# A change to a kernel

A Trainium2 kernel in raw Bass. Each change is traced through the code before it is run; then its result is given, and at the end why.

## The inputs

From the reference program:

~~~python
D_MODEL = 1024
BATCH = 1
SEQ = 256
DEPTH = 1
NSA_HEADS = 8
NSA_KV_GROUPS = 2
NSA_HPG = NSA_HEADS // NSA_KV_GROUPS
NSA_HEAD_DIM = 64
CMP_BLOCK = 32
CMP_STRIDE = 16
CMP_HIDDEN = 256
SLC_BLOCK = 64
SLC_COUNT = 16
WINDOW = 512
Q_BLOCK = 128
ROPE_THETA = 500000.0
ROPE_DIM = NSA_HEAD_DIM // 4
RET_HEADS = 4
RET_HEAD_DIM = 128
RET_CHUNK = 128
RET_ROT_BASE = 10000.0
MLP_HIDDEN = 4 * D_MODEL
NORM_EPS = 1e-6
NEG = -1e30
BIG = 1e30
NSA_Q_W = NSA_HEADS * NSA_HEAD_DIM
NSA_KV_W = NSA_KV_GROUPS * NSA_HEAD_DIM
RET_W = RET_HEADS * RET_HEAD_DIM
IN_SIZES = (NSA_Q_W, NSA_KV_W, NSA_KV_W, NSA_KV_W, NSA_KV_W, NSA_KV_W, NSA_KV_W, 3 * NSA_HEADS,
            RET_W, RET_W, RET_W, RET_W, D_MODEL, D_MODEL)
IN_WIDTH = sum(IN_SIZES)
MEM_LEN = 256
EPS = 1e-6
CHUNK = 64
SSD_D_INNER = D_MODEL
SSD_HEAD_DIM = 64
SSD_HEADS = SSD_D_INNER // SSD_HEAD_DIM
SSD_GROUPS = 2
SSD_STATE = 128
SSD_CONV = 4
SSD_CONV_CH = SSD_D_INNER + 2 * SSD_GROUPS * SSD_STATE
DT_MIN = 1e-3
def setup_inputs(seed=0):
    out = dict(first_inputs(seed))
    for name, value in second_inputs(seed + 1).items():
        if name != "x":
            out[name + "_2"] = value
    return out
def setup_inputs(seed=0):
    import zlib
    import numpy as np
    out = dict(_drawn_inputs(seed))
    spreads = {}
    factors = {'norm_mix': 2.808,
     'cmp_pos_k': 8.0,
     'cmp_pos_v': 2.811,
     'norm_mix_2': 2.838,
     'ssd_conv_b_2': 4.543,
     'ssd_norm_2': 5.445,
     'gla_b_a_2': 8.0,
     'gla_norm_2': 8.0,
     'norm_xattn_2': 8.0,
     'norm_mem_2': 8.0,
     'norm_ffn_2': 12.1,
     'norm_final_2': 8.011,
     'ssd_D_2': 8.0}
    for name, (base, spread) in spreads.items():
        noise = np.random.default_rng([zlib.crc32(name.encode()), seed]).standard_normal(out[name].shape)
        drawn = base * np.exp(spread * noise) if base else spread * noise
        out[name] = __import__('jax').numpy.asarray(drawn.astype(out[name].dtype))
    for name, factor in factors.items():
        out[name] = (out[name] * factor).astype(out[name].dtype)
    return out
~~~

## The kernel

This version passes the check below. Parts that the changes do not touch are left out, as marked.

~~~python
import math
from collections import deque, namedtuple
from contextlib import ExitStack
import numpy as np
import concourse.bass as bass
import concourse.mybir as mybir
F32 = mybir.dt.float32
F32R = mybir.dt.float32r
I32 = mybir.dt.int32
ALU = mybir.AluOpType
ACT = mybir.ActivationFunctionType
AX = mybir.AxisListType
P = 128
D = 1024
# ... lines 15 to 23 left out
            norm_ffn_2=8, conv_w=48, conv_b=12, gla_b=4, pe_k=16, pe_v=16)
ROWS = dict(norm_final=1024, norm_final_2=1024, ssd_dt_bias_2=16, ssd_A_log_2=16, ssd_D_2=16)
MIX, MLP, MIX2, MEM, XATTN, FFN = range(6)
SEMS = (
# ... lines 28 to 34 stand in the diff
    "pad", "conv_in", "conv", "silu", "gated", "Aexp", "dt", "soft_e", "soft_exp", "soft_sq", "soft", "a", "a_twice", "narrow", "sel", "cs_hi", "decays", "X", "Xd", "Xd_hi", "Xd_parts", "E",
    "y_sq", "y_sum", "y_rstd", "y_out", "yT_gain", "yT_hi", "yT", "la", "la_min", "la_ln", "bcum", "bexp", "qt", "kt",
    "klast", "khexp", "kh", "dec", "e2", "r", "o_sum", "o_rstd", "o_out", "oT2_hi", "oT2",
    "px_max", "px", "mk_hi", "mk_lo", "mv_hi", "qx_hi", "pxT_hi", "ox_hi", "last_row", "before", "last_sum", "out_act", "out_rows",
# ... lines 39 to 48 left out
    at, out = 0, {}
# ... lines 50 to 53 left out
def bc(v, axis, shape):
    return v.unsqueeze(axis).to_broadcast(shape)
# ... lines 56 to 61 left out
        self.tensor, self.at = tensor, at
# ... lines 63 to 66 left out
def build(nc, a, out):
    with ExitStack() as ctx:
        def sbuf(name, shape, dt=F32):
            return ctx.enter_context(nc.sbuf_tensor(name, shape, dt))
# ... lines 71 to 73 left out
        x, big = sbuf("x", [P, 2, D]), sbuf("big", [P, 2, D])
        w2k, w2v, wa2 = sbuf("w2k", [P, 2, 2, 64]), sbuf("w2v", [P, 2, 64]), sbuf("wa2", [80, 512])
        ident_, junk, half, ssq = sbuf("ident", [P, P]), sbuf("junk", [P, D]), sbuf("half", [P, 16]), sbuf("ssq", [P, 256])
        rows_rstd = sbuf("rows_rstd", [P, 256])
        final_col = sbuf("final_col", [P, 16])
# ... lines 79 to 82 left out
        psum = ctx.enter_context(nc.psum_tensor("ps", [P, 8, 512], F32))
        s = {n: ctx.enter_context(nc.semaphore("s_" + n)) for n in SEMS}
        landed = [ctx.enter_context(nc.semaphore(f"s_landed{i}")) for i in range(RAW)]
        taken = [ctx.enter_context(nc.semaphore(f"s_taken{b}")) for b in range(8)]
# ... lines 87 to 92 left out
        upper, after = const("upper"), const("after")
# ... lines 94 to 104 left out
        xT = pair(0, 8)
        norm_gain = {MIX: "norm_mix", MLP: "norm_mlp", MIX2: "norm_mix_2", MEM: "norm_mem_2",
                     XATTN: "norm_xattn_2", FFN: "norm_ffn_2"}
        sq_of = {MIX: 0, MLP: 1, MIX2: 2, MEM: 3, XATTN: 4, FFN: 5, "final": 6}
        sums = [[[stat(1) for _ in range(2)] for _ in range(2)] for _ in sq_of]
        rstd2 = [stat(2) for _ in sq_of]
        rstd = [[v[:, t:t + 1] for t in range(2)] for v in rstd2]
        zsums = [[stat(1) for _ in range(2)] for _ in range(2)]
        zsq, zboth, zrstd = ([stat(1) for _ in range(2)] for _ in range(3))
        mlp_rstd, x_scale, x_minus = stat(2), stat(2), stat(2)
        gain2 = final_col[:, 8:16]
# ... lines 116 to 222 left out
        tmpg = chunks(big[:, 0, :], 4)
# ... lines 224 to 232 left out
        pxT = [room_r[:, i:i + 2048].rearrange("p (h m n) -> p h m n", h=4, m=2) for i in (0, 2048)]
        oxT = pair(4096, 8)
        xm, xden = stat(8), stat(8)
# ... lines 236 to 243 stand in the diff
        def gives_back(i):
            return tiles[i - PARTS].release if i >= PARTS else 0
        def tensor(e):
            count, uses, fifo, seen = 0, [0] * 8, deque(range(8)), {}
            def need(sem, n):
                if seen.get(id(sem), 0) < n:
                    seen[id(sem)] = n
                    e.wait_ge(sem, n)
            def out_of(*names):
                for name in names:
                    need(taken[where[name].bank], where[name].use)
            def bank():
                b = fifo.popleft()
                uses[b] += 1
                if uses[b] > 1:
                    need(taken[b], uses[b] - 1)
# ... lines 260 to 273 left out
            def ends(inst, name, b):
                where[name] = Group(b, done(inst), uses[b])
# ... lines 276 to 331 left out
            def tm(name, w, c0, cn, hT, ready, ahead=False, first=0):
                K = w.shape[0] // P
# ... lines 334 to 370 left out
            def first_block(name, w):
                own, n = [bank(), bank()], 512
                def product(w_, k0, t, of, part, begins=False, ends_=False):
                    for k in range(k0, k0 + w_.k):
                        last = e.matmul(psum[:, own[t], :], xT[of][:, k, t * P:t * P + P], part[:, k - k0, :],
                                        start=begins and k == 0, stop=ends_ and k == 7)
# ... lines 377 to 395 stand in the diff
                    last = product(w1, 1, t, 0, w1.l)
# ... lines 397 to 406 stand in the diff
                need(s["lo"], w2.i + 1)
                for t in range(2):
                    last = product(w2, 2, t, 0, w2.l)
                w2.release = done(last)
                yield
                for k0 in (4, 6):
                    w_ = weight(w[k0 * P:(k0 + 2) * P, 0:n], 2, n)
                    need(s["hi"], w_.i + 1)
                    for t in range(2):
                        if k0 == 4:
                            need(s["xT_hi"], 3 + t)
# ... lines 418 to 422 left out
                    for t in range(2):
                        if k0 == 4:
                            need(s["xT"], 3 + t)
# ... lines 426 to 434 left out
            def narrow_in_strips():
                b = bank()
                need(s["narrow"], 32)
                out_of(*(("turn", MIX2, t, q) for t, q in BLOCKS))
                for k in range(8):
                    r = 32 * (k % 4)
                    last = e.matmul(psum[r:r + 32, b, 0:256], narrow[:, k, :], big[:, :, k * P:k * P + P],
# ... lines 442 to 463 left out
            def turn(name, ins):
                b = bank()
                need(s["ident"], 1)
                for i, v in enumerate(ins):
                    last = e.transpose(psum[0:v.shape[1], b, i * P:(i + 1) * P], v, ident)
                ends(last, name, b)
# ... lines 470 to 474 left out
            def spread_rstd(n, u):
                b = bank()
                need(s["spread"], n)
                for t in range(2):
                    last = e.transpose(psum[:, b, t * P:t * P + P], rows_rstd[:, t * P:t * P + P], ident)
                ends(last, ("spread", u), b)
# ... lines 481 to 502 left out
            def after_residual(u, name, first):
                units = lead(first, xT, x_ready(u))
# ... lines 505 to 510 left out
            def residual(u, name, gen):
                for n, _ in enumerate(gen):
# ... lines 513 to 518 left out
            def x_ready(u):
                return lambda k, t=1: need(s["xT"], 4 * u + (1 if k < 4 else 3) + t)
            def mixed_ready(u):
                return lambda k, t=1: need(s["mixT"], 4 * u + k // 2 + 1)
            def idle(n):
                zeros = junk[:, 0:P]
                for _ in range(n):
                    group(psum[:, fifo[0], 0:P], [(zeros, zeros)])
            need(s["zeros"], 1)
# ... lines 528 to 533 stand in the diff
            x_quarter(1)
            w_in = a["w_in"][0]
            units = first_block("qkv", w_in)
            next(units)
            for t in range(2):
                need(s[f"x{t}1"], 16)
                turn_x(MIX, t, 1)
            run(units)
            run(tm("qkv", w_in, 0, 1304, xT, x_ready(MIX), first=1))
            spread_rstd(2, MIX)
            fill = chain(*(tm(name, w_in, c0, 512, xT, x_ready(MIX), True)
                           for name, c0 in (("rq", 1304), ("rk", 1816), ("rg", 2840), ("rv", 2328))),
                         fm("sig", w_in, 3352, 2048, xT, x_ready(MIX)))
# ... lines 547 to 549 left out
            for t in range(2):
                turn(("qT", t), [two_heads(t, 2 * c) for c in range(4)])
# ... lines 552 to 569 left out
            turn("kT", [two_heads(t, at) for at in (KS, KW) for t in range(2)])
            need(s["again"], 1)
            for i, at in enumerate((KC, VC)):
                turn(("win", i), [two_heads(t, at + n) for n in range(2) for t in range(2)])
# ... lines 574 to 1025 left out
        def scalar(e):
# ... lines 1027 to 1033 left out
            def round_tile():
# ... lines 1035 to 1042 left out
                e.activation(t.h, t.raw, ACT.Copy).then_inc(s["hi"], 1)
# ... lines 1044 to 1062 left out
            def emptied(inst, name):
                inst.then_inc(taken[where[name].bank], 1)
            def out_of(name):
                e.wait_ge(taken[where[name].bank], where[name].use)
            def copy_out(dst, src, name, f=ACT.Copy, scale=None):
                full(name)
                emptied(e.activation(dst, src, f, scale=scaled(*scale) if scale else 1.0), name)
            nsum = 0
            def sum_of(v, t, q, u):
                nonlocal nsum
                if nsum >= 2:
                    e.wait_ge(s["sumsq"], nsum - 1)
                h = 512 * (nsum % 2)
                nsum += 1
                e.activation(junk[:, h:h + 512], v[:, t, 512 * q:512 * q + 512], ACT.Square, accum_out=sums[sq_of[u]][t][q],
                             scale=1 / 32).then_inc(s["sumsq"], 1)
            def rounds(u, q, eager=False, ts=(0, 1)):
                for t in ts:
                    name = ("turn", u, t, q)
# ... lines 1082 to 1084 left out
                    e.activation(dst_of[u][0][:, 4 * q:4 * q + 4, t * P:t * P + P],
                                 chunks(big[:, t, 512 * q:512 * q + 512], 4), ACT.Copy).then_inc(s["xT_hi"], 1)
            def mixed(u, sig):
                for q in range(4):
                    full((("second", u), q))
                    e.wait_ge(s["mix"], 4 * u + q + 1)
                    e.activation(mixT[u][0][:, 2 * q:2 * q + 2, :], sig[:, 8 + 2 * q:10 + 2 * q, :], ACT.Copy).then_inc(s["mix_hi"], 1)
            def residual(name, u):
                for q in range(2):
                    for t in range(2):
                        full((name, q, t))
                        if u == "final":
                            out_of((name, q, t))
                            sum_of(x, t, q, u)
                    if u != "final":
                        rounds(u, q, q == 1)
                        if q:
                            until(where["turn", u, 1, 1].at + 1)
# ... lines 1103 to 1111 left out
            for j in range(2):
                c = slice(256 * j, 256 * j + 256)
                e.dma_start(x[:, :, c], xin[:, :, c]).then_inc(s[f"x_quarter{j}"], 16)
            def scaled(u, t):
                if u == MIX2:
                    e.wait_ge(s["zrstd"], t + 1)
                    return zrstd[t]
# ... lines 1119 to 1126 stand in the diff
            quarter_rounded(1)
            round_tile()
            e.dma_start(cols[:, 8:], a["cols"][:, 8:]).then_inc(s["cols"], 16)
            round_tile()
            rounds(MIX, 1, True)
# ... lines 1132 to 1135 left out
            for q in range(2):
                sum_of(x, 0, q, MIX)
# ... lines 1138 to 1141 left out
            for q in range(2):
                sum_of(x, 1, q, MIX)
            def qkv_out(blk):
                for t in range(2):
# ... lines 1146 to 1154 left out
                    copy_out(o, v, ("qkv", blk, t), scale=(MIX, t))
            qkv_out(0)
            qkv_out(1)
            for i, (tab, red) in enumerate(((sin, tmp[2]), (cos, tmp[3]))):
# ... lines 1159 to 1161 left out
            def tm_out(dst, name, blocks, u, f=ACT.Copy):
                for blk in range(blocks):
                    for t in range(2):
# ... lines 1165 to 1167 left out
                        e.activation(dst[:, t, 512 * blk:512 * blk + 512], psum[:, g.bank, :], f,
                                     scale=scaled(u, t)).then_inc(taken[g.bank], 1)
            def projections():
                yield from tm_out(rq, "rq", 1, MIX)
                yield from tm_out(rk, "rk", 1, MIX)
                yield from tm_out(rg, "rg", 1, MIX, ACT.Silu)
                yield from tm_out(rv, "rv", 1, MIX)
# ... lines 1175 to 1194 left out
            e.activation(q_parts[0], qT, ACT.Copy).then_inc(s["qk_hi"], 1)
            out_of("kT")
            e.activation(k_parts[0], kT, ACT.Copy).then_inc(s["qk_hi"], 1)
# ... lines 1198 to 1219 left out
            def scores(p):
# ... lines 1221 to 1227 left out
                for g in range(2):
                    S = halves(psum[:, where["S", p, g].bank, 0:2 * nk])
                    for br in range(2):
                        n = 2 * g + br
                        inst = e.activation(probs_of(p)[:, g, br, :], S[:, br, :], ACT.Exp, bias=nmax[:, p, n:n + 1],
                                            scale=0.125, accum_out=psums[:, p, n:n + 1])
# ... lines 1234 to 1249 left out
            for p in range(8):
# ... lines 1251 to 1259 left out
                if p in (5, 7):
                    t = (p - 5) // 2
                    full(("retT", t))
                    e.activation(retT[0][:, :, t * P:t * P + P], chunks(psum[:, where["retT", t].bank, :], 4),
                                 ACT.Copy).then_inc(s["retT_hi"], 1)
                if p % 4 == 3:
                    t = p // 4
                    full(("O", t))
                    e.activation(nsaT[0][:, :, t * P:t * P + P], chunks(psum[:, where["O", t].bank, :], 4),
                                 ACT.Copy).then_inc(s["oT_hi"], 1)
# ... lines 1270 to 1277 left out
            def sums_rounded(u, q):
                if q in by_sums[u]:
                    n = nth_sums[u][q]
                    e.wait_ge(s["u_sums"], n + 1)
                    e.activation(us[n % 4][0], chunks(u_sums[n % 2], 4), ACT.Copy).then_inc(s["us_hi"], 1)
            def first_copied(u):
                full(("product", u, 1))
                e.activation(joined[:, 0, 256:512], psum[:, where["product", u, 1].bank, 256:512],
                             ACT.Copy).then_inc(s["first_product"], 1)
            def up(q):
# ... lines 1288 to 1299 left out
                e.activation(ups[q % 4][0], r, ACT.Copy).then_inc(s["up_hi"], 1)
# ... lines 1301 to 1306 left out
            for q in range(2):
                for t in range(2):
                    e.wait_ge(s["z"], 2 * q + t + 1)
                    c = slice(512 * q, 512 * q + 512)
                    e.activation(z_squares[:, t, c], z[:, t, c], ACT.Square, accum_out=zsums[t][q], scale=1 / 32).then_inc(s["zsq"], 1)
# ... lines 1312 to 1331 left out
            for t in range(2):
                e.wait_ge(s["zrstd"], t + 1)
                e.activation(x[:, t, :], z[:, t, :], ACT.Copy, scale=rstd[sq_of[MIX2]][t]).then_inc(s["y"], 1)
# ... lines 1335 to 1358 left out
            e.activation(cs, psum[:, where["cs"].bank, 0:256], ACT.Copy).then_inc(s["cs_hi"], 1)
# ... lines 1360 to 1362 left out
            def seg(q):
# ... lines 1364 to 1379 left out
                for t in range(2):
                    out_of(("seg", q, 1))
                    e.activation(E(t, q), E(t, q), ACT.Exp, scale=-1.0).then_inc(s["decays"], 1)
# ... lines 1383 to 1390 left out
            def y_out(t, g):
                full(("yT", t, g))
                e.wait_ge(s["yT_gain"], 2 * g + t + 1)
                e.activation(yT[0][:, 4 * g:4 * g + 4, t * P:t * P + P], chunks(xs[:, t, 512 * g:512 * g + 512], 4),
                             ACT.Copy).then_inc(s["yT_hi"], 1)
# ... lines 1396 to 1399 left out
            e.activation(CB_parts[0], CB[:, :, P:256], ACT.Copy).then_inc(s["Xd_hi"], 1)
            e.wait_ge(s["Xd"], 1)
            e.activation(Xd_parts[0], Xd, ACT.Copy).then_inc(s["Xd_hi"], 1)
# ... lines 1403 to 1418 left out
            e.activation(tmpg, bcum, ACT.Exp, scale=1 / 16).then_inc(s["bexp"], 1)
            e.activation(kt_, bcum, ACT.Exp, scale=-1 / 16).then_inc(s["bexp"], 1)
            until(where["la", 1].at + 5)
            e.wait_ge(s["klast"], 1)
            e.activation(kh, kh, ACT.Exp, scale=1 / 16).then_inc(s["khexp"], 1)
            e.activation(dec.unsqueeze(2), bcum.rearrange("p h (c n) -> p (h c) n", c=4)[:, :, 63:64], ACT.Exp,
                         scale=1 / 16).then_inc(s["dec"], 1)
# ... lines 1426 to 1432 left out
            def o_T(j):
# ... lines 1434 to 1436 left out
                e.activation(oT[0][:, c0:c0 + 4, t * P:t * P + P], chunks(gr[:, t, 512 * (j % 2):512 * (j % 2) + 512], 4),
                             ACT.Copy).then_inc(s["oT2_hi"], 1)
# ... lines 1439 to 1454 left out
            def projections3():
                for q in range(4):
# ... lines 1457 to 1459 left out
                    e.activation(mkT[0][:, 2 * q:2 * q + 2, :], mk[:, 2 * q:2 * q + 2, :], ACT.Copy).then_inc(s["mk_hi"], 1)
                for blk in range(2):
                    for t in range(2):
# ... lines 1463 to 1465 left out
                        e.activation(mv[0][:, t, 512 * blk:512 * blk + 512], psum[:, g.bank, :], ACT.Copy,
                                     scale=scaled(MEM, t)).then_inc(s["mv_hi"], 1)
            put_behind(projections3())
            for q in range(4):
                full(("qx", q))
                e.activation(qx[:, 2 * q:2 * q + 2, :], halves(psum[:, where["qx", q].bank, :]), ACT.Copy).then_inc(s["qx_hi"], 1)
            for h in range(4):
                full(("xS", h))
                e.wait_ge(s["px_max"], h + 1)
                for t in range(2):
                    inst = e.activation(px[:, t, h, :], psum[:, where["xS", h].bank, 256 * t:256 * t + 256], ACT.Exp,
                                        bias=xm[:, 2 * h + t:2 * h + t + 1], scale=x_scale[:, t:t + 1],
# ... lines 1478 to 1482 left out
            def px_T(h):
                full(("pxT", h))
                e.activation(pxT[0][:, h, :, :], halves(psum[:, where["pxT", h].bank, :]), ACT.Copy).then_inc(s["pxT_hi"], 1)
            px_T(0)
            px_T(1)
            for h in range(4):
# ... lines 1489 to 1491 left out
                e.activation(oxT[0][:, 2 * h:2 * h + 2, :], halves(psum[:, where["ox", h].bank, :]),
                             ACT.Copy).then_inc(s["ox_hi"], 1)
            residual("xo", FFN)
            until(where["spread", FFN].at)
            for q in range(11):
# ... lines 1497 to 1506 left out
                e.activation(ups[q % 4][0], tmps[q % 4], ACT.Copy).then_inc(s["up_hi"], 1)
# ... lines 1508 to 1511 left out
            for q, t in ((0, 0), (0, 1), (1, 0)):
                full((name, q, t))
                out_of((name, q, t))
                sum_of(x, t, q, "final")
            full((name, 1, 1))
            out_of((name, 1, 1))
            e.wait_ge(s["sumsq"], nsum - 1)
            e.activation(junk[:, 512:768], x[:, 1, 512:768], ACT.Square, accum_out=sums[sq_of["final"]][1][1],
                         scale=1 / 32).then_inc(s["sumsq"], 1)
# ... lines 1521 to 1536 stand in the diff
            lo, steps, behind, behind_at = 0, 0, iter(()), NEVER
            def step(inst):
                nonlocal steps
# ... lines 1540 to 1543 left out
            def rest_of_tile():
# ... lines 1545 to 1549 left out
                e.tensor_tensor(t.l, t.raw, t.h.bitcast(F32), ALU.subtract).then_inc(s["lo"], 1)
# ... lines 1551 to 1569 left out
            def emptied(inst, name):
                inst.then_inc(taken[where[name].bank], 1)
            def out_of(name):
                e.wait_ge(taken[where[name].bank], where[name].use)
            def bank_of(name):
                return psum[:, where[name].bank, :]
            def tt(o, i0, i1, op):
                return e.tensor_tensor(o, i0, i1, op)
            def ts(o, i, s1, op0, s2=None, op1=None):
                return e.tensor_scalar(o, i, s1, s2, op0) if op1 is None else e.tensor_scalar(o, i, s1, s2, op0, op1)
            def stt(o, i, sc, i1, op0, op1):
                return e.scalar_tensor_tensor(out=o, in0=i, scalar=sc, in1=i1, op0=op0, op1=op1)
            def rest(src, dst, hi_sem, n, done_sem):
                e.wait_ge(s[hi_sem], n)
                tt(dst[1], src, dst[0].bitcast(F32), ALU.subtract).then_inc(s[done_sem], 1)
# ... lines 1585 to 1598 left out
            def join(u, factor):
# ... lines 1600 to 1609 left out
                stt(x[:, 0, 0:512], joined[:, 0, :], factor[0], x[:, 0, 0:512], ALU.mult, ALU.add).then_inc(s["joined"], 1)
                settle()
                out_of(("product", u, 1))
                stt(x[:, 1, 0:512], joined[:, 1, :], factor[1], x[:, 1, 0:512], ALU.mult, ALU.add).then_inc(s["joined"], 1)
# ... lines 1614 to 1629 left out
            def residual(name, u, factor=None, factor_in=None, n=0):
                late = u == MIX2
                def add(q, t):
                    c = slice(512 * q, 512 * q + 512)
                    e.wait_ge(s["pe"], where[name, q, t].at)
                    if factor is None:
                        inst = tt(x[:, t, c], bank_of((name, q, t)), x[:, t, c], ALU.add)
                    else:
                        e.wait_ge(s[factor_in], n + t + 1)
                        inst = stt(x[:, t, c], bank_of((name, q, t)), factor[:, t:t + 1], x[:, t, c], ALU.mult, ALU.add)
                    emptied(inst, (name, q, t))
# ... lines 1641 to 1652 left out
                for t in range(2):
                    if not late:
                        until(where["tail", u].at if u != "final" else where[name, 1, t].at)
# ... lines 1656 to 1660 left out
                if u == MIX2:
                    e.wait_ge(s["rows"], 80)
                    for q in range(2):
                        for t in range(2):
                            c = slice(512 * q, 512 * q + 512)
                            tt(z[:, t, c], x[:, t, c], row("norm_final")[:, c], ALU.mult).then_inc(s["z"], 1)
            def spread(u):
                name = ("spread", u)
                full(name)
                emptied(e.tensor_copy(rows_rstd[:, :], bank_of(name)[:, 0:256]), name)
# ... lines 1671 to 1679 left out
            def gated(u, sig):
                for q in range(4):
# ... lines 1682 to 1686 left out
                    emptied(tt(g, halves(bank_of(name)), g, ALU.mult), name)
            def mixed(u, sig):
                until(where[("first", u), 3].at + 1)
                for q in range(4):
                    g, f, name = sig[:, 8 + 2 * q:10 + 2 * q, :], sig[:, 2 * q:2 * q + 2, :], (("second", u), q)
                    full(name)
                    e.wait_ge(s["gates"], 8 * u + q + 5)
                    emptied(tt(g, halves(bank_of(name)), g, ALU.mult), name)
                    out_of(name)
                    tt(g, g, f, ALU.add).then_inc(s["mix"], 1)
# ... lines 1697 to 1713 stand in the diff
            rests(MIX, 1)
            C1 = 6.28125
            C2 = float(np.float32(np.round((2 * math.pi - C1) * 2.0 ** 18) / 2.0 ** 18))
# ... lines 1717 to 1724 left out
            for t in range(2):
                step(ts(ang[:, t, :], const("inv"), posf[:, t:t + 1], ALU.mult))
            for i, quarter in enumerate((0.0, 0.25)):
                turns, red = (tmp[n][:, 0:144].rearrange("p (t f) -> p t f", t=2) for n in (i, 2 + i))
                settle()
                step(ts(turns, ang, 1 / (2 * math.pi), ALU.mult, quarter, ALU.add))
                settle()
                step(ts(turns, turns, MAGIC, ALU.add))
                settle()
                step(ts(turns, turns, MAGIC, ALU.subtract))
                settle()
                step(stt(red, turns, -C1, ang, ALU.mult, ALU.add))
                settle()
                step(stt(red, turns, -C2, red, ALU.mult, ALU.add))
                settle()
                step(stt(red, turns, -C3, red, ALU.mult, ALU.add))
                if quarter:
                    settle()
                    step(ts(red, red, math.pi / 2, ALU.add))
                settle()
                ts(red, red, TOP, ALU.min, -TOP, ALU.max).then_inc(s["red"], 1)
                until(where["qkv", 0, 1].at + 2)
            rotated = {"q_rot": 0, "r_rot": 0}
            def rotate(o1, o2, i1, i2, c, sn, shape, sem, tmp=tmp):
                n = int(np.prod(shape[1:]))
                names = " ".join("abc"[:len(shape) - 1])
                v = [y[:, 0:n].rearrange(f"p ({names}) -> p {names}", **dict(zip("abc", shape[1:]))) for y in tmp]
                if rotated[sem]:
                    e.wait_ge(s[sem], rotated[sem])
                rotated[sem] += 2
# ... lines 1755 to 1759 left out
                tt(o1, v[0], v[1], ALU.subtract).then_inc(s[sem], 1)
                tt(o2, v[2], v[3], ALU.add).then_inc(s[sem], 1)
# ... lines 1762 to 1793 left out
            for i, pe_col in enumerate(("pe_k", "pe_v")):
# ... lines 1795 to 1798 left out
                tt(win_b[i][:, 0:480].rearrange("p (j g c) -> p j g c", j=16, g=2), src,
                   col(pe_col).unsqueeze(2).unsqueeze(3).to_broadcast([P, 16, 2, 15]), ALU.add).then_inc(s["windows"], 1)
# ... lines 1801 to 1822 left out
            tt(pc2, pc2, bc(mxc, 2, [P, 16, 15]), ALU.subtract).then_inc(s["pc_sub"], 1)
# ... lines 1824 to 1826 left out
            def scores(p):
# ... lines 1828 to 1839 left out
                ts(mx, mx, -0.125, ALU.mult).then_inc(s["nmax"], 1)
# ... lines 1841 to 1849 left out
            tt(pc2, pc2, cf.to_broadcast([P, 16, 15]), ALU.mult).then_inc(s["pc"], 1)
# ... lines 1851 to 1915 left out
            e.wait_ge(s["gain2"], 1)
            e.wait_ge(s["mlp_rstd"], 2)
# ... lines 1918 to 1951 left out
            stt(e_, dt_, -1.0, dt_, ALU.mult, ALU.min).then_inc(s["soft_e"], 1)
# ... lines 1953 to 1973 left out
            stt(a3, dt3, -1.0, bc(Aexp, 1, [P, 2, 16]), ALU.mult, ALU.mult).then_inc(s["a"], 1)
# ... lines 1975 to 2032 left out
            def y_scaled(t, g):
                y, n = xs[:, t, 512 * g:512 * g + 512], 2 * g + t
                e.wait_ge(s["y_rstd"], n + 1)
                ts(y, y, yrs[:, n:n + 1], ALU.mult).then_inc(s["y_out"], 1)
            def y_T(t, g):
# ... lines 2038 to 2044 left out
                tt(l_, v, h_.bitcast(F32), ALU.subtract).then_inc(s["yT"], 1)
# ... lines 2046 to 2085 left out
            stt(tmpg, la, -1.0, la, ALU.mult, ALU.min).then_inc(s["la_min"], 1)
# ... lines 2087 to 2096 left out
            stt(gq, gq, P ** -0.5, tmpg, ALU.mult, ALU.mult).then_inc(s["qt"], 1)
# ... lines 2098 to 2101 left out
            tt(by_chunk(kh), by_chunk(bcum)[:, :, 63:64].to_broadcast([P, 16, 64]), by_chunk(bcum),
               ALU.subtract).then_inc(s["klast"], 1)
# ... lines 2104 to 2109 left out
            tt(ke[:, :, 0:64], kh[:, :, 0:64], dec3[:, :, 1:2].to_broadcast([P, 4, 64]), ALU.mult).then_inc(s["e2"], 1)
            e.tensor_copy(ke[:, :, 64:P], kh[:, :, 64:P]).then_inc(s["e2"], 1)
            e.wait_ge(s["qt"], 1)
            tt(qe[:, :, 64:P], gq[:, :, 192:256], dec3[:, :, 2:3].to_broadcast([P, 4, 64]), ALU.mult).then_inc(s["e2"], 1)
# ... lines 2114 to 2117 left out
            def o_T(j):
# ... lines 2119 to 2121 left out
                gain = col("gla_norm_2").unsqueeze(1).unsqueeze(3).to_broadcast([P, 2, 2, P])
# ... lines 2123 to 2145 left out
            def projections3():
# ... lines 2147 to 2153 left out
                for blk in range(2):
                    for t in range(2):
# ... lines 2156 to 2158 left out
                        e.wait_ge(s["rstd"], 2 * nth_rstd[MEM] + t + 1)
                        stt(mv[1][:, t, c], psum[:, g.bank, :], rstd[sq_of[MEM]][t], mv[0][:, t, c].bitcast(F32),
                            ALU.mult, ALU.subtract).then_inc(taken[g.bank], 1)
# ... lines 2162 to 2168 left out
            for h in range(4):
                full(("xS", h))
                mx = xm[:, 2 * h:2 * h + 2]
                step(e.tensor_reduce(mx, halves(bank_of(("xS", h))), AX.X, ALU.max))
                settle()
                e.wait_ge(s["x_scale"], 2)
# ... lines 2175 to 2180 left out
            def px_T(h):
                until(where["pxT", h].at)
                e.wait_ge(s["pxT_hi"], h + 1)
                emptied(tt(pxT[1][:, h, :, :], halves(bank_of(("pxT", h))), pxT[0][:, h, :, :].bitcast(F32), ALU.subtract),
# ... lines 2185 to 2187 left out
            for h in range(4):
# ... lines 2189 to 2193 left out
                emptied(tt(l_, halves(bank_of(("ox", h))), h_.bitcast(F32), ALU.subtract), ("ox", h))
            residual("xo", FFN)
            spread(FFN)
            for q in range(11):
# ... lines 2198 to 2202 left out
                emptied(tt(r, halves(bank_of(name)), rows_of(2), ALU.mult), name)
# ... lines 2204 to 2206 left out
                emptied(tt(r, halves(bank_of(name)), r, ALU.mult), name)
                rest(r, ups[q % 4], "up_hi", 16 + q + 1, "upT")
                if q in (1, 2):
                    sums_rest(1, q - 1)
            name, gain = ("down", 1), row("norm_final_2")
            e.wait_ge(s["rstd"], 2 * nth_rstd[FFN] + 2)
            def add(q, t):
                full((name, q, t))
                c = slice(512 * q, 512 * q + 512)
                return stt(x[:, t, c], bank_of((name, q, t)), rstd[sq_of[FFN]][t], x[:, t, c], ALU.mult, ALU.add)
# ... lines 2217 to 2227 stand in the diff
            out_of((name, 1, 1))
            tt(big[:, 1, 512:768], part, gain[:, 512:768], ALU.mult).then_inc(s["last_row"], 1)
            full("last")
            emptied(stt(rest_, bank_of("last")[:, 0:256], rstd[sq_of[FFN]][1], rest_, ALU.mult, ALU.add), "last")
            out_of("last")
            e.wait_ge(s["before"], 1)
            e.tensor_tensor_reduce(junk[:, 768:D], rest_, rest_, 1 / D, last_sums[2], ALU.mult, ALU.add, sum_D).then_inc(s["last_sum"], 1)
# ... lines 2235 to 2241 stand in the diff
            steps = 0
            def step(inst):
                nonlocal steps
# ... lines 2245 to 2248 left out
            def rsqrt(o, sem):
                settle()
                e.tensor_tensor(o, o, half[:, 0:o.shape[-1]], ALU.pow).then_inc(s[sem], 1)
            def normed(after_, order):
                for t in range(2):
                    s0, s1 = sums[sq_of[after_]][t]
                    e.wait_ge(s["sumsq"], 4 * sq_of[after_] + order[t])
                    step(e.tensor_scalar(rstd[sq_of[after_]][t], s0, s1, EPS, ALU.add, ALU.add))
                    rsqrt(rstd[sq_of[after_]][t], "rstd")
            def spread(u, r, after):
                if after:
                    e.wait_ge(taken[where[after].bank], where[after].use)
                for t in range(2):
                    e.tensor_copy(rows_rstd[:, t * P:t * P + P], r[t].to_broadcast([P, P])).then_inc(s["spread"], 1)
            def up_sums_of(u, q):
# ... lines 2264 to 2267 left out
                step(e.tensor_tensor(o[:, 0:2, :], v[:, 0:4:3, :], bc(v[:, 1, :], 1, [P, 2, P]), ALU.subtract))
# ... lines 2269 to 2271 left out
                e.tensor_tensor(o[:, 3, :], v[:, 2, :], o[:, 2, :], ALU.subtract).then_inc(s["u_sums"], 1)
# ... lines 2273 to 2279 left out
            def rsqrt_mean(o, ss, n, sem):
                step(e.tensor_scalar(o, ss, 1.0 / n, EPS, ALU.mult, ALU.add))
                rsqrt(o, sem)
# ... lines 2283 to 2286 left out
            normed(MIX, (2, 4))
            e.wait_ge(s["rstd"], 2)
            spread(MIX, rstd[sq_of[MIX]], None)
# ... lines 2290 to 2292 left out
            e.dma_start(final_col[:, 0:8], a["norm_final"].rearrange("(c p) -> p c", p=P),
                        allow_slow_non_contiguous=True).then_inc(s["final_col"], 16)
# ... lines 2295 to 2300 left out
            e.wait_ge(s["final_col"], 16)
            e.wait_ge(s["cols"], 16)
            e.tensor_tensor(gain2, final_col[:, 0:8], col("norm_mix_2"), ALU.mult).then_inc(s["gain2"], 1)
# ... lines 2304 to 2310 left out
            for t in range(2):
                r = rstd[sq_of[MLP]][t]
                e.wait_ge(s["rstd"], 2 * nth_rstd[MLP] + t + 1)
                e.tensor_tensor(mlp_rstd[:, t:t + 1], r, r, ALU.mult).then_inc(s["mlp_rstd"], 1)
            all_up_sums(0)
            e.wait_ge(s["xT"], 4 * MIX2 + 4)
# ... lines 2317 to 2320 left out
            for t in range(2):
                s0, s1 = sums[sq_of[MIX2]][t]
                r, sq, both, rr = rstd[sq_of[MIX2]][t], zsq[t], zboth[t], zrstd[t]
                e.wait_ge(s["sumsq"], 4 * sq_of[MIX2] + 3 + t)
# ... lines 2325 to 2329 left out
                e.wait_ge(s["zsq"], 3 + t)
# ... lines 2331 to 2336 left out
                e.tensor_tensor(rr, rr, r, ALU.mult).then_inc(s["zrstd"], 1)
            e.wait_ge(s["zrstd"], 2)
# ... lines 2339 to 2357 left out
            e.wait_ge(s["rstd"], 2 * nth_rstd[MEM] + 2)
            spread(MEM, rstd[sq_of[MEM]], ("sig2", 7))
            normed(XATTN, (3, 4))
            e.wait_ge(s["rstd"], 2 * nth_rstd[XATTN] + 2)
            for v, f in ((x_scale, 1 / 16), (x_minus, -1 / 16)):
                e.tensor_scalar(v, rstd2[sq_of[XATTN]], f, None, ALU.mult).then_inc(s["x_scale"], 1)
            normed(FFN, (3, 4))
            e.wait_ge(s["rstd"], 2 * nth_rstd[FFN] + 2)
            spread(FFN, rstd[sq_of[FFN]], ("mk", 3))
            all_up_sums(1)
            of, n = sums[sq_of["final"]], 4 * sq_of["final"]
            before_0, before_1, before_D = last_sums
            e.wait_ge(s["sumsq"], n + 2)
# ... lines 2371 to 2373 left out
            e.wait_ge(s["sumsq"], n + 3)
            r = rstd[sq_of["final"]][0]
            step(e.tensor_tensor(r, of[0][1], before_0, ALU.add))
            settle()
            e.tensor_tensor(r, r, half[:, 0:1], ALU.pow).then_inc(s["rstd"], 1)
            e.wait_ge(s["sumsq"], n + 4)
            e.tensor_tensor(before_D, of[1][1], before_1, ALU.add).then_inc(s["before"], 1)
            e.wait_ge(s["last_sum"], 1)
            e.tensor_tensor(rstd[sq_of["final"]][1], sum_D, half[:, 0:1], ALU.pow).then_inc(s["rstd"], 1)
        block.gpsimd(gpsimd)
        def sync(e):
            xin = a["x"].rearrange("b (t p) d -> p (b t) d", p=P)
            e.dma_start(cols[:, 0:8], a["cols"][:, 0:8]).then_inc(s["gain"], 16)
            w1_behind = {7: 0, 9: 1, 11: 2, 12: 3, 17: 4, 18: 5, 19: 6, 21: 7}
            for t in loaded:
# ... lines 2389 to 2396 left out
                        e.dma_start(x[:, half_, 512:], xin[:, half_, 512:]).then_inc(s[f"x{half_}1"], 16)
                n = w1_behind.get(t.i)
                if n is not None:
                    name, to, w1 = ("w1k", w1k, a["cmp_k_w1"][0]) if n < 4 else ("w1v", w1v, a["cmp_v_w1"][0])
# ... lines 2401 to 2410 stand in the diff
    v = {}
    v["upper"] = i[:, None] <= i[None, :]
    v["after"] = i[:, None] > i[None, :]
    v["causal"] = np.where(i[None, :] <= i[:, None], 0.0, NEG)
# ... lines 2415 to 2465 left out
~~~

## The check

Each version is built for the chip and then run in the instruction-level simulator with its race detector on. The run must end, and the outputs must be finite and agree with the reference within bounds. A version can fail by a data race, a semaphore race, a deadlock, NaN or inf, wrong values, a read of memory that it has not written, or a refusal by the build. The simulator fills memory that was never written with NaN and refuses most reads of bytes that still belong to an earlier tile.

## Change 1, to the kernel above

~~~diff
--- before.py
+++ after.py
@@ -28,7 +28,7 @@
     "x_quarter0", "x_quarter1", "x01", "x11", "gain", "ident", "consts", "decay", "cols", "rows", "pos", "w1k", "w1v", "w2k", "w2v", "wa2", "mem", "out",
     "pe", "hi", "lo",
     "act_step", "dve_step", "pool_step",
-    "final_col", "gain2", "sumsq", "zsq", "rstd", "z", "zrstd", "mlp_rstd", "x_scale", "spread", "xT_hi", "xT", "y",
+    "final_col", "gain2", "sumsq", "zsq", "rstd", "z", "zrstd", "mlp_rstd", "x_scale", "spread", "xT_hi", "xT", "x_even_hi", "x_even", "y",
     "zeros", "red", "trig", "q_rot", "r_rot", "gsig", "again", "no_keys", "win_end", "windows", "pc_sub", "pc_exp", "pc", "nmax", "weighed",
     "ret_sq", "ret_rstd", "ret", "oT_hi", "retT_hi", "gates", "mix", "mix_hi", "mixT", "up", "up_hi", "upT",
     "qk_hi", "qk", "w_sums", "u_sums", "us_hi", "usT", "first_product", "joined",
@@ -236,8 +236,6 @@
         mixT = [pair(8192, 8), pair(12288, 8)]
         gain_of = {u: gain2 if u == MIX2 else col(norm_gain[u]) for u in norm_gain}
         dst_of = {MIX: xT, MLP: xT, MIX2: xT, MEM: memT, XATTN: xT, FFN: xT}
-        x_gained = [big[:, :, 256 * j:256 * j + 256].rearrange("p t (c n) -> p c t n", c=2) for j in range(2)]
-        xT_quarter = [[v[:, 2 * j:2 * j + 2, :].rearrange("p c (t n) -> p c t n", t=2) for v in xT] for j in range(2)]
         BLOCKS = [(t, q) for q in range(2) for t in range(2)]
         where, needed = {}, {}
         tiles, loaded, made = [], [], []
@@ -377,19 +375,22 @@
                     return last
                 w0, w1 = (weight(w[k * P:k * P + P, 0:n], 1, n) for k in range(2))
                 need(s["hi"], w0.i + 1)
-                need(s["xT_hi"], 1)
+                need(s["x_even_hi"], 1)
                 for t in range(2):
                     product(w0, 0, t, 0, w0.h, True)
                 need(s["lo"], w0.i + 1)
                 for t in range(2):
                     product(w0, 0, t, 0, w0.l)
-                need(s["xT"], 1)
+                need(s["x_even"], 1)
                 for t in range(2):
                     last = product(w0, 0, t, 1, w0.h)
                 w0.release = done(last)
                 need(s["hi"], w1.i + 1)
+                need(s["xT_hi"], 1)
                 for t in range(2):
                     product(w1, 1, t, 0, w1.h)
+                need(s["xT"], 1)
+                for t in range(2):
                     product(w1, 1, t, 1, w1.h)
                 need(s["lo"], w1.i + 1)
                 for t in range(2):
@@ -397,10 +398,12 @@
                 w1.release = done(last)
                 w2 = weight(w[2 * P:4 * P, 0:n], 2, n)
                 need(s["hi"], w2.i + 1)
+                need(s["x_even_hi"], 2)
                 need(s["xT_hi"], 2)
                 for t in range(2):
                     product(w2, 2, t, 0, w2.h)
                 yield
+                need(s["x_even"], 2)
                 need(s["xT"], 2)
                 for t in range(2):
                     product(w2, 2, t, 1, w2.h)
@@ -528,6 +531,7 @@
             def x_quarter(j):
                 need(s[f"x_quarter{j}"], 16)
                 turn(("quarter", j), [x[:, t, 256 * j + P * c:256 * j + P * c + P] for c in range(2) for t in range(2)])
+                uses[where["quarter", j].bank] -= 1
             idle(6)
             x_quarter(0)
             idle(2)
@@ -1119,8 +1123,13 @@
                 e.wait_ge(s["rstd"], 2 * nth_rstd[u] + t + 1)
                 return rstd[sq_of[u]][t]
             def quarter_rounded(j):
-                out_of(("quarter", j))
-                e.activation(xT_quarter[j][0], x_gained[j], ACT.Copy).then_inc(s["xT_hi"], 1)
+                name = ("quarter", j)
+                e.wait_ge(s["gain"], 16)
+                e.wait_ge(s["pe"], where[name].at)
+                for c, sem in ((0, "x_even_hi"), (1, "xT_hi")):
+                    k = 2 * j + c
+                    e.activation(xT[0][:, k, :], psum[:, where[name].bank, 256 * c:256 * c + 256], ACT.Copy,
+                                 scale=gain_of[MIX][:, k:k + 1]).then_inc(s[sem], 1)
             round_tile()
             quarter_rounded(0)
             round_tile()
@@ -1521,16 +1530,14 @@
             e.wait_ge(s["rstd"], 2 * nth_rstd["final"] + 1)
             e.wait_ge(s["last_row"], 2)
             e.activation(x[:, 0, 0:512], big[:, 0, 0:512], ACT.Copy, scale=rstd[sq_of["final"]][0]).then_inc(s["out_act"], 1)
-            o = out.rearrange("b (t p) d -> p (b t) d", p=P)
-            e.wait_ge(s["out_act"], 1)
-            e.dma_start(o[:, 0, 0:512], x[:, 0, 0:512]).then_inc(s["out"], 16)
             e.wait_ge(s["last_row"], 3)
             e.activation(x[:, 0, 512:D], big[:, 0, 512:D], ACT.Copy, scale=rstd[sq_of["final"]][0]).then_inc(s["out_act"], 1)
             full("last")
             e.wait_ge(s["rstd"], 2 * nth_rstd["final"] + 2)
-            e.activation(x[:, 1, 0:512], big[:, 1, 0:512], ACT.Copy, scale=rstd[sq_of["final"]][1]).then_inc(s["out_act"], 1)
+            e.activation(x[:, 1, 0:384], big[:, 1, 0:384], ACT.Copy, scale=rstd[sq_of["final"]][1]).then_inc(s["out_act"], 1)
+            o = out.rearrange("b (t p) d -> p (b t) d", p=P)
             e.wait_ge(s["out_act"], 3)
-            e.dma_start(o[:, 1, 0:512], x[:, 1, 0:512]).then_inc(s["out"], 16)
+            e.dma_start(o[:, 1, 0:384], x[:, 1, 0:384]).then_inc(s["out"], 16)
             assert hi == len(tiles)
         block.scalar(scalar)
         def vector(e):
@@ -1697,17 +1704,17 @@
                     rest(g, [v[:, 2 * q:2 * q + 2, :] for v in mixT[u]], "mix_hi", 4 * u + q + 1, "mixT")
             e.memset(junk[:, 0:P], 0.0).then_inc(s["zeros"], 1)
             e.wait_ge(s["gain"], 16)
-            def quarter_gained(j):
-                name, shape = ("quarter", j), [P, 2, 2, P]
-                e.wait_ge(s["pe"], where[name].at)
-                emptied(tt(x_gained[j], bank_of(name).rearrange("p (c t n) -> p c t n", c=2, t=2),
-                           gain_of[MIX][:, 2 * j:2 * j + 2].unsqueeze(2).unsqueeze(3).to_broadcast(shape), ALU.mult), name)
-            quarter_gained(0)
+            def quarter_rest(j):
+                name = ("quarter", j)
+                for c, hi_sem, sem in ((0, "x_even_hi", "x_even"), (1, "xT_hi", "xT")):
+                    k = 2 * j + c
+                    e.wait_ge(s[hi_sem], j + 1)
+                    stt(xT[1][:, k, :], bank_of(name)[:, 256 * c:256 * c + 256], gain_of[MIX][:, k:k + 1],
+                               xT[0][:, k, :].bitcast(F32), ALU.mult, ALU.subtract).then_inc(s[sem], 1)
             rest_of_tile()
-            rest(x_gained[0], xT_quarter[0], "xT_hi", 1, "xT")
-            quarter_gained(1)
+            quarter_rest(0)
             rest_of_tile()
-            rest(x_gained[1], xT_quarter[1], "xT_hi", 2, "xT")
+            quarter_rest(1)
             rest_of_tile()
             gains(MIX, 1, True)
             rest_of_tile()
@@ -2217,11 +2224,11 @@
             join(1, rstd[sq_of[FFN]])
             for t in range(2):
                 emptied(add(0, t), (name, 0, t))
+            emptied(add(1, 0), (name, 1, 0))
             for t in range(2):
                 out_of((name, 0, t))
                 tt(big[:, t, 0:512], x[:, t, 0:512], gain[:, 0:512], ALU.mult).then_inc(s["last_row"], 1)
-            for t in range(2):
-                emptied(add(1, t), (name, 1, t))
+            emptied(add(1, 1), (name, 1, 1))
             part, rest_ = x[:, 1, 512:768], x[:, 1, 768:D]
             out_of((name, 1, 0))
             tt(big[:, 0, 512:D], x[:, 0, 512:D], gain[:, 512:D], ALU.mult).then_inc(s["last_row"], 1)
@@ -2235,7 +2242,8 @@
             tt(big[:, 1, 768:D], rest_, gain[:, 768:D], ALU.mult).then_inc(s["last_row"], 1)
             e.wait_ge(s["rstd"], 2 * nth_rstd["final"] + 2)
             e.wait_ge(s["last_row"], 5)
-            ts(x[:, 1, 512:D], big[:, 1, 512:D], rstd[sq_of["final"]][1], ALU.mult).then_inc(s["out_rows"], 1)
+            for c in (slice(384, 640), slice(640, D)):
+                ts(x[:, 1, c], big[:, 1, c], rstd[sq_of["final"]][1], ALU.mult).then_inc(s["out_rows"], 1)
             assert lo == len(tiles)
         block.vector(vector)
         def gpsimd(e):
@@ -2401,10 +2409,11 @@
                     j = 4 * (n % 4)
                     e.dma_start(to[:, j:j + 4, :], w1[j * P:(j + 4) * P, :].rearrange("(k p) n -> p k n", p=P)).then_inc(s[name], 16)
             o = out.rearrange("b (t p) d -> p (b t) d", p=P)
-            for t, (name, n) in enumerate((("out_act", 2), ("out_rows", 1))):
+            for t, c, name, n in ((0, slice(0, 512), "out_act", 1), (0, slice(512, D), "out_act", 2),
+                                  (1, slice(384, 640), "out_rows", 1), (1, slice(640, D), "out_rows", 2)):
                 e.wait_ge(s[name], n)
-                e.dma_start(o[:, t, 512:D], x[:, t, 512:D]).then_inc(s["out"], 16)
-            e.wait_ge(s["out"], 64)
+                e.dma_start(o[:, t, c], x[:, t, c]).then_inc(s["out"], 16)
+            e.wait_ge(s["out"], 80)
         block.sync(sync)
 def shape_constants():
     i = np.arange(P)
~~~

### Trace

1. The diff, hunk by hunk.
- SEMS gains `x_even_hi` and `x_even`.
- The views `x_gained` (in `big`) and `xT_quarter` are removed.
- `first_block`: chunk 0 waits on `x_even_hi`/`x_even` 1; chunk 1 on `xT_hi`/`xT` 1.
- Chunks 2 and 3 also wait on `x_even_hi`/`x_even` 2.
- `x_quarter`: `uses[...]` of the quarter's PSUM bank is decremented.
- Scalar `quarter_rounded`: reads the quarter bank directly, scales by the gain, writes `xT[0][:, k, :]`.
- Scalar tail: one store removed; the third activation and its store shrink to columns 0:384.
- Vector: `quarter_gained` (with its `emptied`) and two `rest` calls give way to `quarter_rest`, which reads the bank and writes `xT[1][:, k, :]`.
- Vector tail: `add(1, 0)` moves ahead of the `last_row` products.
- Vector end: the final scaling becomes 384:640 and 640:D, two increments of `out_rows`.
- Sync: four stores; final wait `out` 80.

2. Layout. `turn` puts input i at columns i·128, and the list runs c outer, t inner. So columns 256c:256c+256 hold chunk 2j+c for both t, which matches `xT[0][:, k, :]` of width 256. The scale `gain_of[MIX][:, k:k + 1]` is a [P,1] pointer; `cols[:, 0:8]` is written by the sync DMA on `gain`, and both engines wait `gain` 16. The `stt` has one PSUM tensor input, one SBUF tensor input and an SBUF pointer, all starting at partition 0; the Trainium skill, PSUM — Partial Sum Buffer, allows a vector instruction one tensor input from PSUM. The result is psum·gain − hi, the same remainder as before.

3. Semaphore counts. Per quarter: `x_even_hi` +1, `xT_hi` +1, `x_even` +1, `xT` +1. After j = 0, 1 each stands at 2. `xT_hi` and `xT` had 2 after the quarters before the change as well, so `need(s["xT_hi"], 3 + t)` and `x_ready` keep their meaning. Tensor side: chunk 0 hi after `x_even_hi` 1, chunk 0 lo after `x_even` 1, chunk 1 after `xT_hi` 1 and `xT` 1, chunks 2, 3 after both semaphores at 2. Every read of `xT` has its writer's increment.

4. Who reads the quarter bank, and when? For j = 0, bank b0:
- A0: scalar reads columns 0:256, after `e.wait_ge(s["pe"], where[name].at)`, increments `x_even_hi` to 1.
- A1: scalar reads columns 256:512 of the same bank, directly behind A0 with no wait, increments `xT_hi` to 1.
- V0: vector waits `x_even_hi` ≥ 1, reads columns 0:256 of b0.
- V1: vector waits `xT_hi` ≥ 1, reads columns 256:512.

V0 is ordered after A0, hence after the transposes. V1 is ordered after A1.

5. Is V0 ordered against A1? V0 waits only on `s[hi_sem]` = `x_even_hi`, which A0 raises. A1 waits on nothing from the vector engine: the two waits in `quarter_rounded` stand before the loop and name `gain` and `pe`. So once A0 completes, A1 and V0 are both free, and both read bank b0 on all 128 partitions, all four quadrants. The skill page of step 2 states that two engines on one bank and quadrant collide, scalar read with vector read included, and also at disjoint columns. Before the change only the vector engine read this bank, and the scalar engine read `big`. The preceding `rest_of_tile()` waits on lines left out, but it concerns a weight tile whose `round_tile()` stands before A0 for tile 0, so its printed position gives no order after A1. For j = 0 nothing printed closes the pair. For j = 1 the pattern repeats on the second bank: `x_even_hi` ≥ 2 frees the vector read of columns 0:256 while the scalar read of 256:512 follows.

6. Bank reuse. The removed `emptied(...)` was the only increment of `taken[b0]`; the removed `out_of(("quarter", j))` goes with it. `bank()` made `uses[b0]` 1, the new line returns it to 0, so the next `bank()` on b0 gets 1 and skips `need(taken[b], ...)`. Counts stay consistent: the later group has `use` 1 and its consumer's increment is the first. Is the overwrite ordered after V1? The fifo hands out bank 0 for quarter 0, 1 for quarter 1, 2 and 3 for `own`, two more for `turn_x(MIX, t, 1)`. Where a bank returns to the fifo is left out. Reuse after `run(units)` lies behind `need(s["x_even"], 2)` and `need(s["xT"], 2)`, which are raised by the last vector reads, themselves after the scalar reads. `idle(2)` writes `fifo[0]`, which after the first pop is bank 1, not yet in use. The printed lines show this ordered.

7. Scalar tail. `out_act` still counts 1, 2, 3. The store of 0:384 waits `out_act` 3. Sync stores row 0 halves at `out_act` 1 and 2. Stores total 1 + 4 = 5, 80 on `out`. Coverage: row 0 whole; row 1 as 0:384, 384:640, 640:1024.

8. Vector tail. New order of `last_row`: 1, 2 (0:512 of each t), 3 (row 0 upper), 4, 5. `add(1, 0)` writes `x[:, 0, 512:D]`, disjoint from the products' inputs at 0:512, and its reader still has `out_of((name, 1, 0))`. `add(1, 1)` precedes `out_of((name, 1, 1))`. Tensor order of the banks is (0,0), (0,1), (1,0), (1,1) as the scalar loop lists them, so no cycle appears.

9. New vector write of `x[:, 1, 384:512]`. Its input `big[:, 1, 384:512]` is written at `last_row` 2, covered by the wait for 5. Earlier readers of those `x` bytes: that same product (covered by `last_row` 5), and scalar `sum_of(x, 1, 0, "final")`. The wait `rstd` at 2·nth+2 follows `last_sum`, which follows `before`, which follows `sumsq` n+4; the sum is finished. The scalar write covers 0:384 only, so the two writers are disjoint.

10. Weighing. Counts, coverage, operands and the tail close on printed lines. Bank reuse closes through the `x_even` and `xT` waits. The one open pair is A1 against V0: two engines reading the quarter's PSUM bank with no semaphore between them, at the very start of the kernel, and again for quarter 1. The lack of order holds on every schedule. The doubt is whether the detector counts two reads at disjoint columns of one bank; the check lists a PSUM bank conflict under data races, so the forecast is a failure there.

Verdict before the run: it fails with a data race (chance of passing: 30 in 100).

### Result

The version failed with a data race.

~~~text
PsumBankConflict: PSUM bank conflict (core 0): DVE READ(ps) and the earlier Activation READ(ps) both use PSUM bank 0, partitions 0-31, and nothing orders them: the earlier instruction is Activation instruction #5 and engine DVE is only synchronized with Activation instructions through #4.
Prior Instruction I-7776 : ACT Activation out=[dt.float32r@room_r_set+256:[[28100, 128], [1, 256]]] in=[dt.float32@ps_set+256:[[4096, 128], [1, 256]], 0, dt.float32@cols_set+1:[[154, 128], [1, 1]], 0] func=ActivationFunctionType.Copy  update:S[s_xT_hi]++1
Current Instruction I-9708 : DVE TensorScalarPtr wait:S[s_x_even_hi]>=1 out=[dt.float32r@room_r_set+2048:[[28100, 128], [1, 256]]] in=[dt.float32@ps_set:[[4096, 128], [1, 256]], dt.float32@cols_set:[[154, 128], [1, 1]], dt.float32@room_r_set:[[28100, 128], [1, 256]]] op0=AluOpType.mult reverse0=False op1=AluOpType.subtract reverse1=False apply_transpose=False is_tensor_scalar_addr=False is_scalar_tensor_tensor=True is_tensor_tensor_scan=False negate_second_output=False  update:S[s_x_even]++1
~~~

## Trying a fix

Step 5 found this pair: Activation #5, raising `s_xT_hi`, is A1; the DVE instruction waiting `s_x_even_hi>=1` is V0, hence synchronized only through #4, A0, on bank 0. `quarter_rest` must wait for `xT_hi` at j + 1 before either read; this mends both quarters.

~~~diff
--- before.py
+++ after.py
@@ -1707,4 +1707,5 @@
             def quarter_rest(j):
                 name = ("quarter", j)
+                e.wait_ge(s["xT_hi"], j + 1)
                 for c, hi_sem, sem in ((0, "x_even_hi", "x_even"), (1, "xT_hi", "xT")):
                     k = 2 * j + c
~~~

Both scalar reads of a quarter's bank now complete before the vector engine reads it, for j = 0 and 1. No count changes, and the printed scalar waits before A1 name only `gain` and `pe`, so no cycle appears. The tensor engine still starts on `x_even_hi`. The remaining risk is a second fault hidden behind this early one, in the bank reuse or the rearranged tail; the printed order there holds. Chance of passing: 88 in 100.

The patched version passed the check.

The pass confirms the order for both quarters, and that no second fault hid in the bank reuse or the tail, though the patched version was not run on a chip. The added wait cures the fault and gives up the overlap of V0 with A1; `x_even` now also comes after A1. "must wait" is too strong: a wait of A1 for `x_even` at j + 1 would also order the pair, the other way round. The forecast of no cycle also depended on the lines of `round_tile()` that are left out; the passing run shows that none arose.

## Why change 1 failed

The rule that decides is from the Trainium skill, PSUM — Partial Sum Buffer: two engines on one bank and quadrant collide, even when both only read and the columns are disjoint. Before the change `quarter_gained` alone read the bank; ScalarE waited in `out_of(("quarter", j))` and read `big`. On a chip, reads that overlapped in time can give status 1004 and wrong data.

The trace in hindsight. The trace's forecast of a data race was right, and step 5 decided it. Step 6's "the only increment of `taken[b0]`" is false as worded: it was the only one for the quarter's group, and later groups on that bank also increment it. Step 10's "the check lists a PSUM bank conflict under data races" is not in the printed check, which names a data race but no PSUM bank conflict. The message settles step 10's doubt whether two reads at disjoint columns count. It also shows that the left-out waits of `rest_of_tile()` in step 5 close nothing for quarter 0, and confirms its bank 0. Step 6's other bank numbers and its reuse rested on left-out lines, and step 8 guessed the tensor order from the scalar loop; the patched version leaves those parts as they were and passes. The repeat for quarter 1 is not reported in the message; the patched version orders it too.

To carry over. When a change lets two engines access one PSUM bank in the same quadrant, check that something orders every pair of their accesses there, including two reads of disjoint columns. A wait on the first half's increment does not cover the instruction that reads the second half.
